# A change to a kernel

A Trainium2 kernel in Tile. Each change is traced through the code before it is run; then its result is given, and at the end why.

## The inputs

From the reference program:

~~~python
D_MODEL = 1024
BATCH = 1
SEQ = 512
DEPTH = 1
N_MIXERS = 2
N_META = 16
N_HEADS = 16
HEAD_DIM = D_MODEL // N_HEADS
N_IDX_HEADS = 8
IDX_DIM = 64
TOPK_MAX = 256
Q_BLOCK = 128
REL_BUCKETS = 32
REL_MAX_DIST = 128
CONV_WIDTH = 31
D_FF = -(-8 * D_MODEL // (3 * 256)) * 256
LN_EPS = 1e-5
DEEPNORM_ALPHA = (2 * DEPTH) ** 0.25
DEEPNORM_BETA = (8 * DEPTH) ** -0.25
N_ATTN_LAYERS = (DEPTH + N_MIXERS - 1) // N_MIXERS
N_CONV_LAYERS = DEPTH // N_MIXERS
ATTN_W = N_HEADS * HEAD_DIM
SPLITS = [ATTN_W, 2 * ATTN_W, 3 * ATTN_W,
          3 * ATTN_W + N_IDX_HEADS * IDX_DIM,
          3 * ATTN_W + N_IDX_HEADS * IDX_DIM + IDX_DIM]
IN_W = SPLITS[-1] + N_IDX_HEADS
kernel_name = "hybrid_dsa_conformer_deepnorm"
_drawn_inputs = setup_inputs
def setup_inputs(seed: int = 0) -> dict:
    key = jax.random.key(seed)
    ks = jax.random.split(key, 24)
    nrm = lambda k, shape, s: jax.random.normal(k, shape, jnp.float32) * s
    D = D_MODEL
    col_scale = jnp.ones((IN_W,), jnp.float32).at[2 * ATTN_W:3 * ATTN_W].set(DEEPNORM_BETA)
    return {
        "x": nrm(ks[0], (BATCH, SEQ, D), 1.0),
        "meta_tokens": nrm(ks[1], (N_META, D), 1.0),
        "rel_bias": nrm(ks[2], (REL_BUCKETS, N_HEADS), 0.5),
        "w_in_attn": nrm(ks[3], (N_ATTN_LAYERS, D, IN_W), D ** -0.5) * col_scale,
        "w_o_attn": nrm(ks[4], (N_ATTN_LAYERS, ATTN_W, D), ATTN_W ** -0.5 * DEEPNORM_BETA),
        "w_pw1": nrm(ks[5], (N_CONV_LAYERS, D, 2 * D), D ** -0.5),
        "b_pw1": nrm(ks[6], (N_CONV_LAYERS, 2 * D), 0.02),
        "w_dw": nrm(ks[7], (N_CONV_LAYERS, CONV_WIDTH, D), CONV_WIDTH ** -0.5),
        "b_dw": nrm(ks[8], (N_CONV_LAYERS, D), 0.02),
        "conv_ln_g": 1.0 + nrm(ks[9], (N_CONV_LAYERS, D), 0.02),
        "conv_ln_b": nrm(ks[10], (N_CONV_LAYERS, D), 0.02),
        "w_pw2": nrm(ks[11], (N_CONV_LAYERS, D, D), D ** -0.5 * DEEPNORM_BETA),
        "b_pw2": nrm(ks[12], (N_CONV_LAYERS, D), 0.02),
        "ln1_g": 1.0 + nrm(ks[13], (DEPTH, D), 0.02),
        "ln1_b": nrm(ks[14], (DEPTH, D), 0.02),
        "ffn_w_gate": nrm(ks[15], (DEPTH, D, D_FF), D ** -0.5),
        "ffn_w_up": nrm(ks[16], (DEPTH, D, D_FF), D ** -0.5),
        "ffn_w_down": nrm(ks[17], (DEPTH, D_FF, D), D_FF ** -0.5 * DEEPNORM_BETA),
        "ln2_g": 1.0 + nrm(ks[18], (DEPTH, D), 0.02),
        "ln2_b": nrm(ks[19], (DEPTH, D), 0.02),
    }
def setup_inputs(seed=0):
    import zlib
    import numpy as np
    out = dict(_drawn_inputs(seed))
    spreads = {}
    factors = {'rel_bias': 2.711, 'ln1_b': 2.746, 'ln2_g': 2.907, 'ln2_b': 2.842}
    for name, (base, spread) in spreads.items():
        noise = np.random.default_rng([zlib.crc32(name.encode()), seed]).standard_normal(out[name].shape)
        drawn = base * np.exp(spread * noise) if base else spread * noise
        out[name] = __import__('jax').numpy.asarray(drawn.astype(out[name].dtype))
    for name, factor in factors.items():
        out[name] = (out[name] * factor).astype(out[name].dtype)
    return out
~~~

## The kernel

This version passes the check below.

~~~python
import math
from contextlib import ExitStack
import numpy as np
import concourse.bass as bass
import concourse.tile as tile
from concourse import mybir
from concourse._compat import with_exitstack
from concourse.masks import make_identity
F32 = mybir.dt.float32
F32R = mybir.dt.float32r
AF = mybir.ActivationFunctionType
ALU = mybir.AluOpType
PSUM = bass.MemoryType.PSUM
P = 128
D = 1024
T = 528
NM = 16
S = 512
NB = 4
KT = D // P
H = 16
HD = 64
NI = 8
DFF = 2816
NF = DFF // P
TOPK = 128
LN_EPS = 1e-5
ALPHA = 2.0 ** 0.25
IDX_SCALE = 8 ** -0.5 * 64 ** -0.5
BIG = 1e30
NONCAUSAL = -3.0e38
TAKEN = -3.3e38
W = [144 + 128 * b for b in range(NB)]
UNIT = 528
TAGS = {"mm": ("mm", 2), "S": ("S", 3), "pt": ("pt", 2), "av": ("av", 1)}
UNITS = {"u": 28, "kq": 14, "lg": 6}
CHUNKS = (3,3,3)
NQ = 8
AHEAD = 2
BY_POOL = 3
SHARE = 640
WARM = 8
PIECES = 2
BESIDE = (0,0,1,1,1,1,1,1)
SKEW = 0
TOP_V, TOP_M, TOP_P = (4.8,1.0,0.6)
FILL0 = (5.3,4.0)
FILL = (2.3,2.0,1.3)
LATER = (2.4,1.4)
FEW = 4
SHARE1 = 128
SHARE2 = (256,256,0,256)
LATE = 3
LATER_K = 4
TAIL = 4
REGIONS = [(1, 0, 0, 0, 272), (3, 0, 272, 0, 240), (0, 1, 0, 0, 144), (3, 1, 144, 240, 288), (2, 2, 0, 0, 400)]
BANK_W = [512, 432, 400]
class Rows:
    PLACE = {0: (0, 0), 1: (0, 144), 2: (1, 0), 3: (2, 0)}
    WIDTH = [416, 400, 528]
    def __init__(self, unit, name, tag="u"):
        self.t = [unit(f"{name}{i}", tag=tag) for i in range(3)]
    def at(self, b, lo, hi):
        i, off = self.PLACE[b]
        return self.t[i][:, off + lo : off + hi]
    def blk(self, b):
        return self.at(b, 0, W[b])
@with_exitstack
def trunk(ctx, tc, a, out):
    nc = tc.nc
    const = ctx.enter_context(tc.tile_pool(name="const", bufs=1))
    wp = ctx.enter_context(tc.tile_pool(name="wp", bufs=1))
    qp = ctx.enter_context(tc.tile_pool(name="qp", bufs=1))
    up = ctx.enter_context(tc.tile_pool(name="up", bufs=1))
    sm = ctx.enter_context(tc.tile_pool(name="sm", bufs=1))
    ps = ctx.enter_context(tc.tile_pool(name="ps", bufs=1, space=PSUM))
    dp = ctx.enter_context(tc.tile_pool(name="dp", bufs=1, space=bass.MemoryType.DRAM))
    def unit(name, dt=F32, tag="u"):
        return up.tile([P, UNIT], dt, name=name, tag=tag, bufs=UNITS[tag])
    def quad(name, n, dt=F32R):
        return qp.tile([P, 4 * UNIT], dt, name=name, tag="q", bufs=NQ)[:, : 4 * n].rearrange("p (j n) -> p j n", j=4)
    def bank(name, tag):
        tag, n = TAGS[tag]
        return ps.tile([P, 512], F32, name=name, tag=tag, bufs=n)
    def small(name, n, bufs=4, dt=F32):
        return sm.tile([P, n], dt, name=name, tag=f"sm{n}", bufs=bufs)
    def act_copy(o, i, scale=1.0):
        nc.scalar.activation(o, i, AF.Copy, scale=scale)
    def sub(eng, o, x, y):
        eng.tensor_tensor(out=o, in0=x, in1=y.bitcast(F32), op=ALU.subtract)
    def raw(name):
        return wp.tile([P, 1056], F32, name=name, tag="wraw", bufs=CHUNKS[0])
    def parted(hi, lo, x, eng):
        act_copy(hi, x)
        sub(eng, lo, x, hi)
    ENG = {"v": nc.vector, "p": nc.gpsimd}
    groups = [
        [("wkw", a["wkw"], 8 * 72, "v")] + [(f"wqi{i}", a["wqi"][i], 1024, "v") for i in range(4)],
        [(f"w{c}{i}", a[f"w{c}"][i], 1024, "p" if i < BY_POOL else "v") for i in range(8) for c in "qk"]
        + [(f"wo{c}", a["wo4"][0, c], 1024, "v") for c in range(4)]
        + [(f"wr{c}", a["wo4"][1, c], 1024, "v") for c in range(4)],
        [(f"w{c}{f}", a[f"w{c}"][f], 1024, e) for f in range(NF) for c, e in (("g", "v" if f else "p"), ("u", "p"))]
        + [(f"wd{th}_{f}", a["wd"][f], 1024, "v") for th in range(2) for f in range(NF - TAIL)],
    ]
    where = {c[0]: (g, i) for g in groups for i, c in enumerate(g)}
    loaded, split, owed = {}, {}, []
    def load(group, i):
        if i < len(group):
            nm, src, n, _ = group[i]
            if nm not in loaded:
                loaded[nm] = raw(f"r_{nm}")[:, :n]
                nc.sync.dma_start(loaded[nm], src)
    def cut(group, i, late=False):
        if i < len(group):
            nm, _, n, eng = group[i]
            if nm not in split:
                load(group, i)
                hi = wp.tile([P, 1024], F32R, name=f"h_{nm}", tag="whi", bufs=CHUNKS[1])[:, :n]
                lo = wp.tile([P, 1024], F32R, name=f"l_{nm}", tag="wlo", bufs=CHUNKS[2])[:, :n]
                act_copy(hi, loaded[nm])
                split[nm] = (hi, lo)
                if late:
                    for e, c0, c1 in ((nc.vector, 0, SHARE), (nc.gpsimd, SHARE, n)):
                        owed.append((e, lo[:, c0:c1], loaded[nm][:, c0:c1], hi[:, c0:c1]))
                else:
                    sub(ENG[eng], lo, loaded[nm], hi)
    def settle(*engs):
        for x in [x for x in owed if not engs or x[0] in engs]:
            sub(*x)
            owed.remove(x)
    def chunk(name):
        group, i = where[name]
        if name not in split:
            cut(group, i)
        settle()
        return split[name]
    def ahead(name, late=False):
        group, i = where[name]
        cut(group, i + 1, late)
        for j in range(2, AHEAD + 2):
            load(group, i + j)
    def rows_load(name, src, tag="u"):
        x = [unit(f"{name}r{k}", tag=tag)[:, :512] for k in range(KT)]
        for k in range(KT):
            nc.sync.dma_start(x[k], src[k])
        return x
    def rows_cut(name, x, k, eng):
        hi, lo = (unit(f"{name}{c}{k}", F32R)[:, :512] for c in "hl")
        parted(hi, lo, x[k], eng)
        return hi, lo
    ctx.enter_context(tc.manual_schedule())
    g_in, g_qk, g_ff = groups
    pieces = {}
    def piece_load(i, z):
        nm, src, n, _ = g_in[i]
        if z == 0:
            pieces[i] = raw(f"r_{nm}")[:, :n]
        n //= PIECES
        nc.sync.dma_start(pieces[i][:, z * n : z * n + n], src[:, z * n : z * n + n])
    def piece_cut(i, z):
        nm, _, n, _ = g_in[i]
        if z == 0:
            split[nm] = [wp.tile([P, 1024], F32R, name=f"{c}_{nm}", tag=f"w{t}", bufs=CHUNKS[j])[:, :n]
                         for j, c, t in ((1, "h", "hi"), (2, "l", "lo"))]
            loaded[nm] = pieces[i]
        n //= PIECES
        parted(*(x[:, z * n : z * n + n] for x in (*split[nm], pieces[i])), nc.vector)
    hq = [(quad(f"hTh{q}", T), quad(f"hTl{q}", T), quad(f"hTr{q}", T, F32)) for q in range(2)]
    hc = [tuple(x[:, k % 4] for x in hq[k // 4]) for k in range(KT)]
    for k in range(KT):
        z, new = k * PIECES // KT, k * PIECES % KT == 0
        if new:
            piece_load(0, z)
        nc.sync.dma_start(hc[k][2], a["hT"][k])
        if new:
            piece_load(1, z)
    hTh, hTl = ([hq[k // 4][i][:, k % 4] for k in range(KT)] for i in range(2))
    ident = const.tile([P, P], F32, name="ident")
    make_identity(nc, ident)
    half_neg = const.tile([P, 1], F32, name="half_neg")
    nc.gpsimd.memset(half_neg, -0.5)
    hm = const.tile([P, KT, 64], F32R, name="hm")
    nc.gpsimd.memset(hm.bitcast(F32), 0.0)
    def mm3(o, terms):
        for i, (lh, ll, rh, rl) in enumerate(terms):
            nc.tensor.matmul(o, lh, rh, start=i == 0, stop=False)
            nc.tensor.matmul(o, lh, rl, start=False, stop=False)
            nc.tensor.matmul(o, ll, rh, start=False, stop=i == KT - 1)
            yield
    def run(steps):
        for _ in steps:
            pass
    def keys(pk, t0, t1, *heads):
        rows = [pk[64 * j : 64 * j + 64, : t1 - t0] for j in range(2)]
        for x, ka in zip(rows, heads):
            act_copy(ka[0:64, t0:t1], x)
        for x, ka in zip(rows, heads):
            sub(nc.vector, ka[64:128, t0:t1], x, ka[0:64, t0:t1])
    def swapped(ka, name):
        kb = unit(name, F32R, "kq")
        nc.sync.dma_start(kb[0:64, :].bitcast(F32), ka[64:128, :].bitcast(F32))
        nc.sync.dma_start(kb[64:128, :].bitcast(F32), ka[0:64, :].bitcast(F32))
        return kb
    def scores(q2, ka, kb, name):
        banks = [bank(f"{name}S{i}", "S") for i in range(3)]
        for b, i, c, k0, n in REGIONS:
            o = banks[i][:, c : c + n]
            nc.tensor.matmul(o, q2[:, b * P : (b + 1) * P], ka[:, k0 : k0 + n], start=True, stop=False)
            nc.tensor.matmul(o, q2[:, b * P : (b + 1) * P], kb[:, k0 : k0 + n], start=False, stop=True)
        return banks
    HALF = ((0, 264), (264, 528))
    def queries(pq, scale, names):
        rows = [pq[64 * j : 64 * j + 64, :] for j in range(2)]
        q2 = [unit(name, F32R, "kq") for name in names]
        for x, q in zip(rows, q2):
            act_copy(q[0:64, :S], x, scale=scale)
        for x, q in zip(rows, q2):
            if scale == 1.0:
                sub(nc.vector, q[64:128, :S], x, q[0:64, :S])
            else:
                nc.vector.scalar_tensor_tensor(
                    q[64:128, :S], x, scale, q[0:64, :S].bitcast(F32), op0=ALU.mult, op1=ALU.subtract
                )
        return q2
    def project(name, n0, n1, o):
        wh, wl = chunk(name)
        return mm3(
            o, [(wh[:, k * P : (k + 1) * P], wl[:, k * P : (k + 1) * P], hTh[k][:, n0:n1], hTl[k][:, n0:n1]) for k in range(KT)]
        )
    def index_queries(i):
        pq = bank(f"p_qi{i}", "mm")
        yield from project(f"wqi{i}", NM, T, pq)
        qi[2 * i : 2 * i + 2] = queries(pq, 1.0, [f"qi{2 * i + j}" for j in range(2)])
    qi = []
    first = index_queries(0)
    warm = bank("warm", "av")
    for _ in range(WARM):
        nc.tensor.matmul(warm[:64, :], hm[:, 0, :], hm.rearrange("p k n -> p (k n)"), start=True, stop=True)
    piece_cut(0, 0)
    wh, wl = (x.rearrange("p (k n) -> p k n", k=KT) for x in split["wkw"])
    ki = unit("ki", F32R, "kq")
    wiT = unit("wiT")
    pk = [bank(f"pki{t0}", "S") for t0, _ in HALF]
    kw = [
        mm3(pk[i][:72, :264], [(wh[:, k, :], wl[:, k, :], hTh[k][:, t0:t1], hTl[k][:, t0:t1]) for k in range(KT)])
        for i, (t0, t1) in enumerate(HALF)
    ]
    for k in range(KT):
        z, new = k * PIECES // KT, k * PIECES % KT == 0
        if new and k:
            piece_cut(0, z)
        parted(*hc[k], nc.vector)
        for x in kw:
            next(x)
        if new:
            piece_cut(1, z)
        for _ in range(BESIDE[k]):
            next(first)
        if k == 0:
            load(g_in, 2)
    cut(g_in, 2)
    load(g_in, 3)
    for i, (t0, t1) in enumerate(HALF):
        act_copy(wiT[64:72, t0:t1], pk[i][64:72, :264], scale=IDX_SCALE)
        keys(pk[i], t0, t1, ki)
    kib = swapped(ki, "kib")
    load(g_in, 4)
    for q in range(2):
        for z in range(2):
            nc.gpsimd.tensor_copy(hm[:, 4 * q : 4 * q + 4, 32 * z : 32 * z + 16], hq[q][z][:, :, 0:16].bitcast(F32))
    wvr = rows_load("wv0", a["wv"][0])
    rel, oneh, rsb = (unit(n, tag="kq") for n in ("rel", "oneh", "rsb"))
    nc.sync.dma_start(rel[:32, :H], a["rel"])
    nc.sync.dma_start(oneh[:32, :384], a["onehot"])
    def bias_rows():
        pr = bank("pr", "av")
        nc.tensor.matmul(pr[:H, :384], rel[:32, :H], oneh[:32, :384], start=True, stop=True)
        act_copy(rsb[:H, :384], pr[:H, :384])
        rdram = dp.tile([H, 384], F32, name="rdram")
        nc.sync.dma_start(rdram, rsb[:H, :384])
        rbig = dp.tile([H, P, 384], F32, name="rbig")
        nc.sync.dma_start(rbig, rdram.rearrange("h (o c) -> h o c", o=1).to_broadcast([H, P, 384]))
        return rbig
    v2 = [quad(f"v{t}", 512) for t in range(NB)]
    v2v = [x.rearrange("p g (h d) -> p (g h) d", d=P) for x in v2]
    vmv = [None, None]
    def value_block(hf, t, wv, meanwhile=0.0):
        pv = bank(f"pv{hf}{t}", "mm")
        ts = slice(NM + P * t, NM + P * (t + 1))
        yield from mm3(pv, ((hTh[k][:, ts], hTl[k][:, ts], *wv[k]) for k in range(KT)))
        if meanwhile:
            top(meanwhile)
        pvv = pv.rearrange("p (h d) -> p h d", d=HD)
        dst = v2v[t][:, 8 * hf : 8 * hf + 8]
        act_copy(dst[:, :, 0:64], pvv)
        sub(nc.vector, dst[:, :, 64:128], pvv, dst[:, :, 0:64])
    def value_meta(hf, wv):
        pm = bank(f"pm{hf}", "mm")
        for k in range(KT):
            wh, wl = wv[k]
            nc.tensor.matmul(pm[:64, :], hm[:, k, :], wh, start=k == 0, stop=False)
            nc.tensor.matmul(pm[:64, :], hm[:, k, :], wl, start=False, stop=k == KT - 1)
            yield
        top(TOP_M)
        vmv[hf] = unit(f"vm{hf}", F32R)[:, :512].rearrange("p (h d) -> p h d", d=P)
        mt, ms = unit(f"mt{hf}", tag="lg"), unit(f"ms{hf}", tag="lg")
        act_copy(mt[0:32, :512], pm[32:64, :])
        nc.vector.tensor_tensor(out=ms[0:32, :512], in0=pm[0:32, :], in1=mt[0:32, :512], op=ALU.add)
        msv = ms[0:32, :512].rearrange("p (h d) -> p h d", d=HD)
        for g in range(2):
            src, dst = msv[:, 4 * g : 4 * g + 4, :], vmv[hf][0:32]
            if g:
                dst = unit(f"mu{hf}", F32R, "lg")[0:32, :512].rearrange("p (h d) -> p h d", d=P)
            act_copy(dst[:, :, 0:64], src)
            nc.gpsimd.tensor_tensor(out=dst[:, :, 64:128], in0=src, in1=dst[:, :, 0:64].bitcast(F32), op=ALU.subtract)
            for r in (64, 96) if g else (32,):
                nc.sync.dma_start(vmv[hf][r : r + 32].bitcast(F32), dst.bitcast(F32))
    score = Rows(unit, "score")
    wv = []
    cut(g_in, 3)
    run(first)
    def between():
        for i in range(1, 4):
            yield from index_queries(i)
        for t in range(2):
            yield from value_block(0, t, wv)
    fill = between()
    for h in range(NI):
        for _ in range(4 if h else 5):
            next(fill)
        banks = scores(qi[h], ki, kib, f"i{h}")
        if h == 0:
            pw = bank("pw", "av")
            for b in range(NB):
                nc.tensor.transpose(
                    pw[:, 8 * b : 8 * b + 8], wiT[64:72, NM + P * b : NM + P * (b + 1)], ident[64:72, 64:72]
                )
            wi = const.tile([P, NB * NI], F32, name="wi")
            nc.vector.tensor_copy(wi, pw[:, : NB * NI])
        relu = [unit(f"relu{h}_{m}", tag="lg") for m in range(3)]
        for m in range(3):
            nc.scalar.activation(relu[m][:, : BANK_W[m]], banks[m][:, : BANK_W[m]], AF.Relu)
        if h == 3:
            rbig = bias_rows()
        if h == 0:
            cut(g_in, 4)
        if h >= 2:
            wv += [rows_cut("wv0", wvr, k, nc.gpsimd) for k in range(len(wv), min(KT, len(wv) + 2))]
        for b, m, c, k0, n in REGIONS:
            src, dst, w = relu[m][:, c : c + n], score.at(b, k0, k0 + n), wi[:, NI * b + h : NI * b + h + 1]
            if h == 0:
                nc.vector.tensor_scalar(dst, src, w, None, op0=ALU.mult)
            else:
                nc.vector.scalar_tensor_tensor(dst, src, w, dst, op0=ALU.mult, op1=ALU.add)
    def causal(rows, b, fill):
        d = rows.at(b, NM + P * b, NM + P * (b + 1))
        nc.gpsimd.affine_select(d, d, [[-1, P]], ALU.is_ge, fill, base=0, channel_multiplier=1)
    least = sm.tile([P, W[0]], F32, name="least")
    mask = score
    bm = Rows(unit, "bm")
    def masked(b):
        if b:
            nc.vector.tensor_scalar(score.blk(b), score.blk(b), -3.2e38, BIG, op0=ALU.is_gt, op1=ALU.mult)
            nc.vector.tensor_copy(bm.at(b, 0, W[b] - 256), mask.at(b, 0, W[b] - 256))
        else:
            nc.vector.tensor_scalar(score.blk(0), least[:, ::-1], -3.2e38, BIG, op0=ALU.is_lt, op1=ALU.mult)
            causal(mask, 0, BIG)
    def top_steps():
        for b in range(NB):
            causal(score, b, NONCAUSAL)
        nc.vector.tensor_scalar(least, score.blk(0)[:, ::-1], -1.0, None, op0=ALU.mult)
        row = [score.blk(b) if b else least for b in range(NB)]
        first = [0] + [SKEW * (b - 1) for b in range(1, NB)]
        rounds = [(W[0] - TOPK) // 8] + [TOPK // 8] * 3
        for r in range(TOPK // 8 + first[-1]):
            blocks = [b for b in range(NB) if first[b] <= r < first[b] + rounds[b]]
            mx = {b: small(f"mx{r}_{b}", 8, bufs=8) for b in blocks}
            for b in blocks:
                nc.vector.max(mx[b], row[b])
                yield W[b] + 60
            for b in blocks:
                nc.vector.match_replace(row[b], mx[b], row[b], TAKEN)
                yield W[b] + 60
            for b in blocks:
                if r == first[b] + rounds[b] - 1:
                    masked(b)
                    yield W[b] + 60
    steps = top_steps()
    budget = [0.0]
    def top(us):
        budget[0] += 960 * us
        while budget[0] > 0:
            cost = next(steps, None)
            if cost is None:
                return
            budget[0] -= cost
    wvr = rows_load("wv1", a["wv"][1], "kq")
    load(g_qk, 0)
    load(g_qk, 1)
    top(TOP_V)
    run(fill)
    cut(g_qk, 0)
    wv0, wv = wv, []
    for t in (2, 3):
        run(value_block(0, t, wv0, TOP_V))
        wv += [rows_cut("wv1", wvr, k, nc.gpsimd) for k in range(2 * t - 4, 2 * t - 2)]
    cut(g_qk, 1)
    run(value_meta(0, wv0))
    Q2, KA, KB = {}, {}, {}
    using = [None]
    def pair(p):
        pq = bank(f"p_q{p}", "mm")
        steps = project(f"wq{p}", NM, T, pq)
        using[0] = f"wq{p}"
        if p < 2:
            ahead(f"wq{p}")
        for k, _ in enumerate(steps):
            if k < KT - 1:
                yield 0.65
        Q2[2 * p], Q2[2 * p + 1] = queries(pq, -0.125, [f"q{2 * p + j}" for j in range(2)])
        yield 0.65
        ka = [unit(f"ka{2 * p + j}", F32R, "kq") for j in range(2)]
        for i, (t0, t1) in enumerate(HALF):
            pk = bank(f"p_k{p}_{i}", "mm")
            steps = project(f"wk{p}", t0, t1, pk[:, :264])
            if i == 0:
                using[0] = f"wk{p}"
                if p < 2:
                    ahead(f"wk{p}")
            for k, _ in enumerate(steps):
                if k < KT - 1:
                    yield 0.33
            keys(pk, t0, t1, *ka)
            if i:
                for j in range(2):
                    KA[2 * p + j], KB[2 * p + j] = ka[j], swapped(ka[j], f"kb{2 * p + j}")
            yield 0.33
    def early(p):
        due = 0.0
        for cost in pair(p):
            due += cost
            if due > 2.6:
                top(TOP_P * due)
                due = 0.0
            if p == 0 and len(wv) < KT:
                wv.append(rows_cut("wv1", wvr, len(wv), nc.gpsimd))
    tzs = {}
    def bias_load(h):
        if h < H:
            tzs[h] = sm.tile([P, 256], F32, name=f"tz{h}", tag="tz", bufs=2)
            nc.sync.dma_start(
                tzs[h], bass.AP(tensor=rbig.tensor, offset=rbig.offset + h * P * 384 + 127, ap=[[383, P], [1, 256]])
            )
    def stream(late=True):
        group, i = g_qk, where[using[0]][1]
        n = sum(c[0] in split for c in group)
        if n < min(i + 3, where["wo3"][1]):
            cut(group, n, late)
            n += 1
        load(group, n)
        load(group, n + 1)
    early(0)
    for t in range(NB):
        run(value_block(1, t, wv, TOP_V))
    run(value_meta(1, wv))
    bias_load(0)
    bias_load(1)
    early(1)
    ahead("wk1")
    cut(g_qk, where["wk2"][1])
    top(1000)
    att = [None] * 8
    def bias(h, order=(1, 0, 3, 2)):
        if h < H:
            for b in order:
                n = min(W[b], 256)
                nc.gpsimd.tensor_tensor(
                    out=bm.at(b, W[b] - n, W[b]), in0=mask.at(b, W[b] - n, W[b]), in1=tzs[h][:, 256 - n :], op=ALU.add
                )
    def logits(h, banks, order):
        lg, mn = Rows(unit, f"lg{h}", "lg"), small(f"mn{h}", 5)
        for i in order:
            b, m, c, k0, n = REGIONS[i]
            init = mn[:, 1:2] if k0 else 3e38
            nc.vector.tensor_tensor_reduce(
                out=lg.at(b, k0, k0 + n), in0=banks[m][:, c : c + n], in1=bm.at(b, k0, k0 + n),
                scale=1.0, scalar=init, op0=ALU.add, op1=ALU.min, accum_out=mn[:, i : i + 1],
            )
        return lg, mn, small(f"den{h}", 4)
    def exps(lg, mn, den, n):
        b, i = ((1, 0), (0, 2), (3, 3), (2, 4))[n]
        nc.scalar.activation(
            lg.blk(b), lg.blk(b), AF.Exp, bias=mn[:, i : i + 1], scale=-1.0, accum_out=den[:, b : b + 1]
        )
    def normalise(h, lg, den, blocks=range(NB)):
        b0, b1 = min(blocks), max(blocks) + 1
        rec = small(f"rec{h}", 4)
        nc.vector.reciprocal(rec[:, b0:b1], den[:, b0:b1])
        for b in blocks:
            nc.gpsimd.tensor_tensor(
                out=lg.blk(b), in0=lg.blk(b), in1=rec[:, b : b + 1].to_broadcast([P, W[b]]), op=ALU.mult
            )
    PLAN = [
        ([(0, b, b * P) for b in range(4)], 512),
        ([(1, b, (b - 1) * P) for b in (1, 2, 3)] + [(3, 3, 384)], 512),
        ([(-1, b, b * P) for b in range(4)], 512),
        ([(2, b, (b - 2) * P) for b in (2, 3)], 256),
    ]
    parts = {}
    def turn(h, lg, n):
        pieces, cols = PLAN[n]
        pt = bank(f"pt{h}_{n}", "pt")
        for j, b, c in pieces:
            if j < 0:
                nc.tensor.transpose(pt[0:32, c : c + P], lg.at(b, 0, 32), ident)
            else:
                nc.tensor.transpose(pt[:, c : c + P], lg.at(b, NM + j * P, NM + (j + 1) * P), ident)
        return pt
    def part(h, n, pt):
        pieces, cols = PLAN[n]
        hi = unit(f"pt{h}_{n}", F32R)
        if pieces[0][0] < 0:
            r = 64 * (h // 4 % 2)
            act_copy(hi[r : r + 32, :cols], pt[0:32, :cols])
            sub(nc.vector, hi[r + 32 : r + 64, :cols], pt[0:32, :cols], hi[r : r + 32, :cols])
            parts[h, n] = (hi[r : r + 64, :cols],)
            return
        lo = hi[:, 256:] if cols == 256 else unit(f"ptl{h}_{n}", F32R)
        act_copy(hi[:, :cols], pt[:, :cols])
        sub(nc.vector, lo[:, :cols], pt[:, :cols], hi[:, :cols])
        parts[h, n] = (hi[:, :cols], lo[:, :cols])
    def values(h):
        r = 64 * (h // 4 % 2)
        av = bank(f"av{h}", "av")
        uses = [(0, 0, 0, 512), (1, 1, 0, 384), (3, 1, 384, 128), (-1, 2, 0, 512), (2, 3, 0, 256)]
        for u, (j, n, c, w) in enumerate(uses):
            lhs = vmv[h // 8][r : r + 64, h % 4, :] if j < 0 else v2v[j][:, h, :]
            pr = parts[h, n]
            for z, x in enumerate(pr):
                nc.tensor.matmul(
                    av[:, 512 - w :], lhs, x[:, c : c + w],
                    start=u == 0 and z == 0, stop=u == 4 and z == len(pr) - 1,
                )
        if att[h // 2] is None:
            att[h // 2] = unit(f"att{h // 2}")
        tmp = unit(f"avt{h}")
        act_copy(tmp[0:64, :S], av[64:128, :])
        o = 64 * (h % 2)
        nc.vector.tensor_tensor(out=att[h // 2][o : o + 64, :S], in0=av[0:64, :], in1=tmp[0:64, :S], op=ALU.add)
    ready = [0]
    athq = []
    ath, atl = [], []
    def halves():
        p = len(ath)
        if p < FEW:
            hi, lo = (unit(f"at{c}{p}", F32R)[:, :S] for c in "hl")
        else:
            if not athq or p == 4:
                athq.append((quad(f"ath{p}", S), quad(f"atl{p}", S)))
            hi, lo = (x[:, p % 4] for x in athq[-1])
        act_copy(hi, att[p][:, :S])
        sub(nc.vector, lo, att[p][:, :S], hi)
        ath.append(hi)
        atl.append(lo)
    def projections():
        for p in range(2, 8):
            yield from pair(p)
        paired.append(True)
        yield from first_outputs()
    po = {}
    def out_terms(hf, k, b):
        bs = slice(b * P, (b + 1) * P)
        if hf == 0:
            wh, wl = (x[:, (k % 2) * 512 : (k % 2) * 512 + 512] for x in chunk(f"wo{k // 2}"))
        else:
            wh, wl = wo1[k]
        for i, (l, r) in enumerate(((ath[k], wh), (ath[k], wl), (atl[k], wh))):
            nc.tensor.matmul(po[hf, b], l[:, bs], r, start=k == 0 and i == 0, stop=k == KT - 1 and i == 2)
    def halved(most=8):
        n = KT if paired else FEW
        for _ in range(most):
            if len(ath) < min(n, ready[0] // 2):
                halves()
    def second_half(c):
        x = loaded[f"wr{c}"]
        if c % 2 == 0:
            woq.append(quad(f"woh{c}", 512))
        hi = woq[-1][:, 2 * (c % 2) : 2 * (c % 2) + 2]
        act_copy(hi.rearrange("p j n -> p (j n)"), x)
        for j in range(2):
            k = 2 * c + j
            lo = unit(f"wol{k}", F32R, "kq" if k < 2 else "lg" if k < 5 else "u")[:, :512]
            sub((nc.gpsimd, nc.vector)[c % 2], lo, x[:, 512 * j : 512 * j + 512], hi[:, j])
            wo1.append((hi[:, j], lo))
        load(g_qk, where[f"wr{c}"][1] + 2)
    def first_outputs():
        for b in range(2):
            po[0, b] = bank(f"po0{b}", "mm")
        for k in range(6):
            if k % 2 == 0:
                using[0] = f"wo{k // 2}"
            while len(ath) <= k:
                yield None
            for b in range(2):
                out_terms(0, k, b)
                yield 0.65
        while not free:
            yield None
        for b in (2, 3):
            po[0, b] = bank(f"po0{b}", "S")
        po[1, 0] = bank("po10", "S")
        for k in range(6):
            for b in (2, 3):
                out_terms(0, k, b)
                yield 0.65
            if k == 1:
                cut(g_qk, where["wo3"][1], True)
                load(g_qk, where["wr1"][1])
            if k > 1:
                second_half(k - 2)
        for k in range(6):
            out_terms(1, k, 0)
            yield 0.65
            if k == 0:
                load(g_ff, 0)
                load(g_ff, 1)
            if k > 3:
                cut(g_ff, k - 4)
        for k in (6, 7):
            while len(ath) <= k:
                yield None
            for b in range(NB):
                out_terms(0, k, b)
                yield 0.65
                if k == 7:
                    residual(0, b)
    paired, free, wo1, woq = [], [], [], []
    y, gb1 = [], {}
    def broadcast(names, tiles):
        for n in names:
            for hf in range(2):
                t = tiles[n, hf] = unit(f"{n}_{hf}", tag="kq")[:, :512]
                nc.sync.dma_start(t, a[n][:, hf * 512 : hf * 512 + 512].to_broadcast([P, 512]))
    def x_load():
        for b in range(NB):
            y.append([unit(f"y{b}{hf}", tag="kq")[:, :512] for hf in range(2)])
            for hf in range(2):
                nc.sync.dma_start(y[b][hf], a["x"][b * P : (b + 1) * P, hf * 512 : hf * 512 + 512])
    stats = [small(f"st{b}", 12) for b in range(NB)]
    def residual(hf, b):
        nc.vector.scalar_tensor_tensor(y[b][hf], y[b][hf], ALPHA, po[hf, b], op0=ALU.mult, op1=ALU.add)
        nc.vector.bn_stats(stats[b][:, 6 * hf : 6 * hf + 6], y[b][hf])
    rest = projections()
    due = [0.0]
    def fill(us):
        due[0] += us
        while due[0] > 0:
            cost = next(rest, None)
            if cost is None:
                return
            due[0] -= cost
    bias(0, (0, 1, 2, 3))
    last = None
    for h in range(H + 1):
        while h < H and h not in KB:
            fill(0.1)
        if h < H:
            banks = scores(Q2[h], KA[h], KB[h], f"a{h}")
        if h == H:
            fill(FILL[2])
        if h:
            t0, t1 = turn(h - 1, last, 0), turn(h - 1, last, 1)
        if h < H:
            now = logits(h, banks, range(5) if h else (2, 0, 4, 1, 3))
            if h:
                bias(h + 1)
            if h == H - 1:
                free.append(True)
                broadcast(("g1", "b1"), gb1)
            bias_load(h + 2)
            if h == 0:
                fill(FILL0[0])
            exps(*now, 0)
        if h:
            part(h - 1, 0, t0)
        if h < H:
            exps(*now, 1)
        if h:
            part(h - 1, 1, t1)
        if 0 < h < H:
            normalise(h, now[0], now[2], (0, 1))
        settle(nc.vector)
        if h < H:
            exps(*now, 2)
            exps(*now, 3)
        if h == 0:
            normalise(h, now[0], now[2])
            bias(1)
            stream()
            fill(FILL0[1])
            stream()
        else:
            fill((LATER if paired else FILL)[0])
        if h:
            t2, t3 = turn(h - 1, last, 2), turn(h - 1, last, 3)
        if 0 < h < H:
            normalise(h, now[0], now[2], (2, 3))
        settle()
        if h:
            part(h - 1, 2, t2)
            part(h - 1, 3, t3)
            halved(2)
        fill((LATER if paired else FILL)[1])
        if h:
            values(h - 1)
            ready[0] = h
        stream()
        if h < H:
            last = now[0]
        if h == H - 2:
            x_load()
    settle()
    halved()
    fill(1000)
    def finish_norm(b, mv, name, gb, g, o, n):
        r, m = small(f"{name}r{b}", 1, bufs=6), small(f"{name}m{b}", 1, bufs=6)
        nc.vector.tensor_scalar(r, mv[:, 1:2], LN_EPS, None, op0=ALU.add)
        nc.gpsimd.tensor_tensor(out=r, in0=r, in1=half_neg, op=ALU.pow)
        nc.gpsimd.tensor_scalar(m, mv[:, 0:1], r, -1.0, op0=ALU.mult, op1=ALU.mult)
        z = y[b][1][:, n:]
        nc.scalar.activation(z, z, AF.Identity, scale=r, bias=m)
        nc.gpsimd.tensor_tensor(out=z, in0=z, in1=gb[g, 1][:, n:], op=ALU.mult)
        nc.gpsimd.tensor_tensor(out=z, in0=z, in1=gb[o, 1][:, n:], op=ALU.add)
        for q, n in ((0, 512), (1, n)):
            if not n:
                continue
            z = y[b][q][:, :n]
            nc.vector.scalar_tensor_tensor(z, z, mv[:, 0:1], gb[g, q][:, :n], op0=ALU.subtract, op1=ALU.mult)
            nc.vector.scalar_tensor_tensor(z, z, r, gb[o, q][:, :n], op0=ALU.mult, op1=ALU.add)
    h1 = [(quad(f"h1h{q}", S), quad(f"h1l{q}", S)) for q in range(2)]
    h1h, h1l = ([h1[k // 4][i][:, k % 4] for k in range(KT)] for i in range(2))
    def norm(b):
        mv = small(f"mv{b}", 2)
        nc.vector.bn_aggr(mv, stats[b])
        finish_norm(b, mv, "n", gb1, "g1", "b1", SHARE1)
    def turn_norm(b):
        for q in range(2):
            pt = bank(f"tz{b}{q}", "pt")
            for i in range(4):
                nc.tensor.transpose(pt[:, i * P : (i + 1) * P], y[b][q][:, i * P : (i + 1) * P], ident)
            ptv = pt.rearrange("p (i n) -> p i n", i=4)
            hi, lo = (x[:, :, b * P : (b + 1) * P] for x in h1[q])
            act_copy(hi, ptv)
            sub(nc.vector, lo, ptv, hi)
    for b in range(NB):
        if b:
            po[1, b] = bank(f"po1{b}", "mm")
        for k in range(0 if b else 6, KT):
            out_terms(1, k, b)
            if b > 1 and k == LATE:
                turn_norm(b - 2)
        residual(1, b)
        norm(b)
        if b == 0:
            load(g_ff, 2)
    hh, hl = [], []
    hq = []
    def widen(nm, o, n0, n1):
        wh, wl = chunk(nm)
        return mm3(
            o[:, n0:n1],
            ((wh[:, k * P : (k + 1) * P], wl[:, k * P : (k + 1) * P], h1h[k][:, n0:n1], h1l[k][:, n0:n1]) for k in range(KT)),
        )
    for f in range(NF):
        pg = [bank(f"p_wg{f}", "mm"), bank(f"p_wu{f}", "S")]
        for n0, n1 in ((0, 2 * P), (2 * P, S)) if f == 0 else ((0, S),):
            for o, nm in zip(pg, (f"wg{f}", f"wu{f}")):
                if n1 == S:
                    ahead(nm)
                for k, _ in enumerate(widen(nm, o, n0, n1)):
                    if n1 < S and k == LATER_K:
                        turn_norm(2 + (nm == "wu0"))
        if f == NF - 1:
            ahead("wd0_0")
        sg = unit(f"sg{f}", tag="lg")[:, :S]
        nc.scalar.activation(sg, pg[0], AF.Silu)
        nc.vector.tensor_tensor(out=sg, in0=pg[1], in1=sg, op=ALU.mult)
        if f < 8:
            if f % 4 == 0:
                hq.append((quad(f"hh{f}", S), quad(f"hl{f}", S)))
            hi, lo = (x[:, f % 4] for x in hq[f // 4])
        else:
            hi, lo = unit(f"hh{f}", F32R)[:, :S], unit(f"hl{f}", F32R)[:, :S]
        act_copy(hi, sg)
        sub(nc.vector, lo, sg, hi)
        hh.append(hi)
        hl.append(lo)
    gb2 = {}
    broadcast(("g2", "b2"), gb2)
    last, kept = [], []
    def keep(f):
        i = (f - 1) // 4
        if f % 4 == 1 and i < TAIL:
            kept.append(raw(f"r_last{i}")[:, :1024])
            nc.sync.dma_start(kept[i], a["wd"][NF - TAIL + i])
        if f % 4 == 3 and i < TAIL:
            if i % 2 == 0:
                last.append((quad(f"wdh{i}", 512), quad(f"wdl{i}", 512)))
                last.append(last[-1])
            hi, lo = last[i] = tuple(
                x[:, 2 * (i % 2) : 2 * (i % 2) + 2].rearrange("p j n -> p (j n)") for x in last[i]
            )
            parted(hi, lo, kept[i], nc.vector)
    for th in range(2):
        outs = [(b, c, c + 512) for b in (2 * th, 2 * th + 1) for c in (0, 512)]
        tags = ("pt", "pt", "av", "S")
        if th:
            outs[3:] = [(3, 512, 768), (3, 768, 1024)]
            tags = ("mm", "mm", "S", "S", "S")
        pd = {o: bank(f"pd{o[0]}{o[1]}", t)[:, : o[2] - o[1]] for o, t in zip(outs, tags)}
        steps = [(f, o) for f in range(NF - TAIL) for o in outs] + [(f, o) for o in outs for f in range(NF - TAIL, NF)]
        done = {}
        for f, o in steps:
            b, c0, c1 = o
            if f < NF - TAIL:
                wh, wl = chunk(f"wd{th}_{f}")
                if o == outs[0]:
                    ahead(f"wd{th}_{f}")
                    if th == 0:
                        keep(f)
            else:
                wh, wl = last[f - NF + TAIL]
                if th == 0 and o == outs[0] and f < NF - 1:
                    i = where["wd1_0"][1] + f - NF + TAIL
                    cut(g_ff, i)
                    load(g_ff, i + 2)
            bs = slice(b * P, (b + 1) * P)
            for i, (l, r) in enumerate(((hh[f], wh), (hh[f], wl), (hl[f], wh))):
                nc.tensor.matmul(
                    pd[o], l[:, bs], r[:, c0:c1], start=f == 0 and i == 0, stop=f == NF - 1 and i == 2
                )
            if f < NF - 1:
                continue
            if b not in done:
                done[b] = (small(f"su{b}", 18, bufs=2), [])
            su, n = done[b]
            z = y[b][c0 // 512][:, c0 % 512 : c0 % 512 + c1 - c0]
            nc.vector.scalar_tensor_tensor(z, z, ALPHA, pd[o], op0=ALU.mult, op1=ALU.add)
            nc.vector.bn_stats(su[:, 6 * len(n) : 6 * len(n) + 6], z)
            n.append(z)
            if c1 < D:
                continue
            mv = small(f"mw{b}", 2)
            nc.vector.bn_aggr(mv, su[:, : 6 * len(n)])
            finish_norm(b, mv, "f", gb2, "g2", "b2", SHARE2[b])
            for q, lo, hi, eng in ((0, 0, 512, nc.sync), (1, 0, SHARE2[b], nc.scalar), (1, SHARE2[b], 512, nc.sync)):
                if lo < hi:
                    eng.dma_start(out[b * P : (b + 1) * P, q * 512 + lo : q * 512 + hi], y[b][q][:, lo:hi])
def _by_column(w, n):
    k = w.shape[0] // P
    return np.ascontiguousarray(w.reshape(k, P, n, P).transpose(2, 1, 0, 3).reshape(n, P, k * P))
def _by_row(w):
    return np.ascontiguousarray(w.reshape(KT, P, 2, 512).transpose(2, 0, 1, 3))
def _onehot():
    m = np.zeros((32, 384), np.float32)
    for i in range(384):
        d = max(255 - i, 0)
        b = d if d < 16 else min(16 + int(math.log(d / 16) / math.log(128 / 16) * 16), 31)
        m[31, i] += 1.0
        m[b, i] -= 1.0
    return m
def kernel(**inputs):
    import concourse.bacc as bacc
    from concourse.bass_utils import run_bass_kernel_spmd
    v = {k: np.asarray(inputs[k]) for k in inputs}
    w = v["w_in_attn"][0]
    h = np.concatenate([v["meta_tokens"], v["x"][0]], axis=0)
    arrays = {
        "hT": h.T.reshape(KT, P, T),
        "x": v["x"][0],
        "rel": v["rel_bias"],
        "onehot": _onehot(),
        "wkw": w[:, 3584:3656].reshape(KT, P, 72).transpose(1, 0, 2).reshape(P, KT * 72),
        "wqi": _by_column(w[:, 3072:3584], 4),
        "wv": _by_row(w[:, 2048:3072]),
        "wq": _by_column(w[:, 0:1024], 8),
        "wk": _by_column(w[:, 1024:2048], 8),
        "wo4": _by_row(v["w_o_attn"][0]).reshape(2, 4, 2, P, 512).transpose(0, 1, 3, 2, 4).reshape(2, 4, P, 1024),
        "wg": _by_column(v["ffn_w_gate"][0], NF),
        "wu": _by_column(v["ffn_w_up"][0], NF),
        "wd": v["ffn_w_down"][0].reshape(NF, P, D),
        "g1": v["ln1_g"],
        "b1": v["ln1_b"],
        "g2": v["ln2_g"],
        "b2": v["ln2_b"],
    }
    nc = bacc.Bacc("TRN2", target_bir_lowering=False, num_devices=1)
    feed, aps = {}, {}
    for name, x in arrays.items():
        x = np.ascontiguousarray(x)
        feed[f"in_{name}"] = x
        aps[name] = nc.dram_tensor(f"in_{name}", x.shape, mybir.dt.from_np(x.dtype), kind="ExternalInput").ap()
    out = nc.dram_tensor("out", (S, D), F32, kind="ExternalOutput").ap()
    with tile.TileContext(nc, schedule_with_timeline_sim=True) as tc:
        trunk(tc, aps, out)
    r = run_bass_kernel_spmd(nc, [feed], core_ids=[0])
    return r.results[0]["out"].reshape(1, S, D)
~~~

## The check

Each version is built for the chip and then run in the instruction-level simulator with its race detector on. The run must end, and the outputs must be finite and agree with the reference within bounds. A version can fail by a data race, a semaphore race, a deadlock, NaN or inf, wrong values, a read of memory that it has not written, or a refusal by the build. The simulator fills memory that was never written with NaN and refuses most reads of bytes that still belong to an earlier tile. Tile gives a tile its slot at its first write; tiles of one tag take their slots in the order in which the code first writes them, while other ready work may be reordered; a deadlock over slots is found when the kernel is built. The race detector takes semaphore waits and drains, with what follows from them, as order. Queue order serves between TensorE's matmuls and transposes, except in the row-tile case below; on another engine it does not order a compute instruction's write after an earlier compute instruction's read, whatever the distance. It also counts as data races, when nothing orders them, two engines on one PSUM bank and 32-partition quadrant, reads included; two matmuls from different row tiles of one tiling mode into one bank and quadrant; and two Pool instructions in which different Q7 cores both read or both write the same 16 partitions, the cores being counted from each operand's start partition. A wait on an engine's compute instruction covers its earlier compute instructions. Most reads of SBUF or PSUM bytes last written under another tensor's name are refused, padding included.

## Change 1, to the kernel above

~~~diff
--- before.py
+++ after.py
@@ -33,7 +33,10 @@
 W = [144 + 128 * b for b in range(NB)]
 UNIT = 528
 TAGS = {"mm": ("mm", 2), "S": ("S", 3), "pt": ("pt", 2), "av": ("av", 1)}
-UNITS = {"u": 28, "kq": 14, "lg": 6}
+UNITS = {"u": 27, "kq": 14}
+LGW, LGN = 1600, 2
+LG_AT = {0: 0, 3: 272, 1: 800, 2: 1072}
+META = (0, 3, 1, 2)
 CHUNKS = (3,3,3)
 NQ = 8
 AHEAD = 2
@@ -55,6 +58,16 @@
 TAIL = 4
 REGIONS = [(1, 0, 0, 0, 272), (3, 0, 272, 0, 240), (0, 1, 0, 0, 144), (3, 1, 144, 240, 288), (2, 2, 0, 0, 400)]
 BANK_W = [512, 432, 400]
+class Logits:
+    def __init__(self, x):
+        self.x = x
+    def at(self, b, lo, hi):
+        return self.x[:, LG_AT[b] + lo : LG_AT[b] + hi]
+    def blk(self, b):
+        return self.at(b, 0, W[b])
+    def meta(self):
+        rows = self.x.rearrange("p (r c) -> p r c", r=2)[:, :, :544]
+        return rows.rearrange("p r (s c) -> p r s c", s=2)[:, :, :, :NM]
 class Rows:
     PLACE = {0: (0, 0), 1: (0, 144), 2: (1, 0), 3: (2, 0)}
     WIDTH = [416, 400, 528]
@@ -77,6 +90,15 @@
     dp = ctx.enter_context(tc.tile_pool(name="dp", bufs=1, space=bass.MemoryType.DRAM))
     def unit(name, dt=F32, tag="u"):
         return up.tile([P, UNIT], dt, name=name, tag=tag, bufs=UNITS[tag])
+    def wide(name, dt=F32):
+        return up.tile([P, LGW], dt, name=name, tag="lg", bufs=LGN)
+    thirds = []
+    def third(name, dt=F32):
+        if not thirds or thirds[-1][1] == 3 or thirds[-1][2] != dt:
+            thirds.append([wide(name, dt), 0, dt])
+        x, i, _ = thirds[-1]
+        thirds[-1][1] += 1
+        return x[:, i * UNIT : (i + 1) * UNIT]
     def quad(name, n, dt=F32R):
         return qp.tile([P, 4 * UNIT], dt, name=name, tag="q", bufs=NQ)[:, : 4 * n].rearrange("p (j n) -> p j n", j=4)
     def bank(name, tag):
@@ -177,6 +199,10 @@
     hTh, hTl = ([hq[k // 4][i][:, k % 4] for k in range(KT)] for i in range(2))
     ident = const.tile([P, P], F32, name="ident")
     make_identity(nc, ident)
+    diag = const.tile([P, S], mybir.dt.bfloat16, name="diag")
+    nc.gpsimd.memset(diag, 0.0)
+    for g, b in enumerate(META):
+        nc.gpsimd.memset(diag[32 * g : 32 * g + 32, b * P : (b + 1) * P], 1.0)
     half_neg = const.tile([P, 1], F32, name="half_neg")
     nc.gpsimd.memset(half_neg, -0.5)
     hm = const.tile([P, KT, 64], F32R, name="hm")
@@ -302,19 +328,19 @@
             nc.tensor.matmul(pm[:64, :], hm[:, k, :], wl, start=False, stop=k == KT - 1)
             yield
         top(TOP_M)
-        vmv[hf] = unit(f"vm{hf}", F32R)[:, :512].rearrange("p (h d) -> p h d", d=P)
-        mt, ms = unit(f"mt{hf}", tag="lg"), unit(f"ms{hf}", tag="lg")
+        mt, ms = third(f"mt{hf}"), third(f"ms{hf}")
         act_copy(mt[0:32, :512], pm[32:64, :])
         nc.vector.tensor_tensor(out=ms[0:32, :512], in0=pm[0:32, :], in1=mt[0:32, :512], op=ALU.add)
         msv = ms[0:32, :512].rearrange("p (h d) -> p h d", d=HD)
+        vmv[hf] = []
         for g in range(2):
-            src, dst = msv[:, 4 * g : 4 * g + 4, :], vmv[hf][0:32]
-            if g:
-                dst = unit(f"mu{hf}", F32R, "lg")[0:32, :512].rearrange("p (h d) -> p h d", d=P)
+            x = unit(f"vm{hf}{g}", F32R)[:, :512]
+            src, dst = msv[:, 4 * g : 4 * g + 4, :], x[0:32].rearrange("p (h d) -> p h d", d=P)
             act_copy(dst[:, :, 0:64], src)
             nc.gpsimd.tensor_tensor(out=dst[:, :, 64:128], in0=src, in1=dst[:, :, 0:64].bitcast(F32), op=ALU.subtract)
-            for r in (64, 96) if g else (32,):
-                nc.sync.dma_start(vmv[hf][r : r + 32].bitcast(F32), dst.bitcast(F32))
+            for r in (16, 32, 64):
+                nc.sync.dma_start(x[r : 2 * r].bitcast(F32), x[0:r].bitcast(F32))
+            vmv[hf].append(x.rearrange("p (h d) -> p h d", d=P))
     score = Rows(unit, "score")
     wv = []
     cut(g_in, 3)
@@ -337,7 +363,7 @@
                 )
             wi = const.tile([P, NB * NI], F32, name="wi")
             nc.vector.tensor_copy(wi, pw[:, : NB * NI])
-        relu = [unit(f"relu{h}_{m}", tag="lg") for m in range(3)]
+        relu = [third(f"relu{h}_{m}") for m in range(3)]
         for m in range(3):
             nc.scalar.activation(relu[m][:, : BANK_W[m]], banks[m][:, : BANK_W[m]], AF.Relu)
         if h == 3:
@@ -478,7 +504,7 @@
                     out=bm.at(b, W[b] - n, W[b]), in0=mask.at(b, W[b] - n, W[b]), in1=tzs[h][:, 256 - n :], op=ALU.add
                 )
     def logits(h, banks, order):
-        lg, mn = Rows(unit, f"lg{h}", "lg"), small(f"mn{h}", 5)
+        lg, mn = Logits(wide(f"lg{h}")), small(f"mn{h}", 5)
         for i in order:
             b, m, c, k0, n = REGIONS[i]
             init = mn[:, 1:2] if k0 else 3e38
@@ -503,38 +529,45 @@
     PLAN = [
         ([(0, b, b * P) for b in range(4)], 512),
         ([(1, b, (b - 1) * P) for b in (1, 2, 3)] + [(3, 3, 384)], 512),
-        ([(-1, b, b * P) for b in range(4)], 512),
         ([(2, b, (b - 2) * P) for b in (2, 3)], 256),
     ]
-    parts = {}
+    parts, metas = {}, {}
+    def meta_parts(h, lg):
+        x = metas[h] = sm.tile([P, P], F32R, name=f"mh{h}", tag="mh", bufs=1)
+        xv = x.rearrange("p (r s t j) -> p r s t j", r=2, s=2, t=2)
+        act_copy(xv[:, :, :, 0, :], lg.meta())
+        nc.vector.tensor_tensor(
+            out=xv[:, :, :, 1, :], in0=lg.meta(), in1=xv[:, :, :, 0, :].bitcast(F32), op=ALU.subtract
+        )
     def turn(h, lg, n):
         pieces, cols = PLAN[n]
         pt = bank(f"pt{h}_{n}", "pt")
         for j, b, c in pieces:
-            if j < 0:
-                nc.tensor.transpose(pt[0:32, c : c + P], lg.at(b, 0, 32), ident)
-            else:
-                nc.tensor.transpose(pt[:, c : c + P], lg.at(b, NM + j * P, NM + (j + 1) * P), ident)
+            nc.tensor.transpose(pt[:, c : c + P], lg.at(b, NM + j * P, NM + (j + 1) * P), ident)
+        if n == 2:
+            nc.tensor.transpose(pt[:, cols : cols + P], metas[h].bitcast(F32), ident)
         return pt
     def part(h, n, pt):
         pieces, cols = PLAN[n]
         hi = unit(f"pt{h}_{n}", F32R)
-        if pieces[0][0] < 0:
-            r = 64 * (h // 4 % 2)
-            act_copy(hi[r : r + 32, :cols], pt[0:32, :cols])
-            sub(nc.vector, hi[r + 32 : r + 64, :cols], pt[0:32, :cols], hi[r : r + 32, :cols])
-            parts[h, n] = (hi[r : r + 64, :cols],)
-            return
         lo = hi[:, 256:] if cols == 256 else unit(f"ptl{h}_{n}", F32R)
         act_copy(hi[:, :cols], pt[:, :cols])
         sub(nc.vector, lo[:, :cols], pt[:, :cols], hi[:, :cols])
         parts[h, n] = (hi[:, :cols], lo[:, :cols])
+        if n == 2:
+            x = unit(f"bd{h}", F32R)[:, :S]
+            nc.vector.tensor_tensor(
+                out=x.rearrange("p (b q) -> p b q", q=P),
+                in0=pt[:, cols : cols + P].rearrange("p (o q) -> p o q", o=1).to_broadcast([P, NB, P]),
+                in1=diag.rearrange("p (b q) -> p b q", q=P),
+                op=ALU.mult,
+            )
+            parts[h, 3] = (x,)
     def values(h):
-        r = 64 * (h // 4 % 2)
         av = bank(f"av{h}", "av")
-        uses = [(0, 0, 0, 512), (1, 1, 0, 384), (3, 1, 384, 128), (-1, 2, 0, 512), (2, 3, 0, 256)]
+        uses = [(0, 0, 0, 512), (1, 1, 0, 384), (3, 1, 384, 128), (2, 2, 0, 256), (-1, 3, 0, 512)]
         for u, (j, n, c, w) in enumerate(uses):
-            lhs = vmv[h // 8][r : r + 64, h % 4, :] if j < 0 else v2v[j][:, h, :]
+            lhs = vmv[h // 8][h // 4 % 2][:, h % 4, :] if j < 0 else v2v[j][:, h, :]
             pr = parts[h, n]
             for z, x in enumerate(pr):
                 nc.tensor.matmul(
@@ -589,7 +622,7 @@
         act_copy(hi.rearrange("p j n -> p (j n)"), x)
         for j in range(2):
             k = 2 * c + j
-            lo = unit(f"wol{k}", F32R, "kq" if k < 2 else "lg" if k < 5 else "u")[:, :512]
+            lo = (third(f"wol{k}", F32R) if 2 <= k < 5 else unit(f"wol{k}", F32R, "kq" if k < 2 else "u"))[:, :512]
             sub((nc.gpsimd, nc.vector)[c % 2], lo, x[:, 512 * j : 512 * j + 512], hi[:, j])
             wo1.append((hi[:, j], lo))
         load(g_qk, where[f"wr{c}"][1] + 2)
@@ -682,6 +715,7 @@
                 fill(FILL0[0])
             exps(*now, 0)
         if h:
+            meta_parts(h - 1, last)
             part(h - 1, 0, t0)
         if h < H:
             exps(*now, 1)
@@ -702,13 +736,12 @@
         else:
             fill((LATER if paired else FILL)[0])
         if h:
-            t2, t3 = turn(h - 1, last, 2), turn(h - 1, last, 3)
+            t2 = turn(h - 1, last, 2)
         if 0 < h < H:
             normalise(h, now[0], now[2], (2, 3))
         settle()
         if h:
             part(h - 1, 2, t2)
-            part(h - 1, 3, t3)
             halved(2)
         fill((LATER if paired else FILL)[1])
         if h:
@@ -782,7 +815,7 @@
                         turn_norm(2 + (nm == "wu0"))
         if f == NF - 1:
             ahead("wd0_0")
-        sg = unit(f"sg{f}", tag="lg")[:, :S]
+        sg = third(f"sg{f}")[:, :S]
         nc.scalar.activation(sg, pg[0], AF.Silu)
         nc.vector.tensor_tensor(out=sg, in0=pg[1], in1=sg, op=ALU.mult)
         if f < 8:
~~~

### Trace

1. Hunks in order.
 - Constants: `UNITS` drops "u" from 28 to 27 and loses "lg". `LGW, LGN = 1600, 2`, `LG_AT` and `META` are added.
 - `Logits`: one 1600-column tile per head, with a four-piece meta view.
 - `wide`/`third`: tag "lg" becomes two slots of 6400 bytes, and `third` hands out three 528-column pieces of each.
 - `diag`: bf16 [128, 512], one full Pool memset and four of 32 partitions.
 - `value_meta`: `mt`/`ms` become thirds; one u unit per head group of four, copied to rows 16, 32 and 64 by DMA.
 - `relu`: thirds.
 - `logits`: `Logits(wide(...))`.
 - `PLAN`, `meta_parts`, `turn`, `part`, `values`: meta probabilities as a [128,128] tile "mh", transposed into pt columns 256:384, spread by `diag` into unit `bd`.
 - `second_half`: wol2..4 become F32R thirds.
 - Loop: `meta_parts` added, `t3` removed.
 - FFN: `sg` becomes a third.

2. Space. The u tag loses 2112 bytes per partition. lg goes from 6×2112 = 12672 to 2×6400 = 12800. diag adds 1024 and mh adds 512. Net: -2112+128+1024+512 = -448 bytes. SBUF does not grow.

3. `Logits` layout. W = 144, 272, 400, 528. Block 0 covers 0..144, block 3 covers 272..800, block 1 covers 800..1072, block 2 covers 1072..1472. Nothing overlaps and 1472 < 1600. `meta()` splits 1600 as 2×800, keeps 544 and splits that as 2×272, so the pieces start at 0, 272, 800, 1072: blocks 0, 3, 1, 2, which is `META`. `REGIONS` writes every column that `blk` and `meta` read. Closed.

4. Are the meta sums right? `mh` column is 32g + 16t + j, with t=0 hi and t=1 lo, and both halves are written before the transpose. After `nc.tensor.transpose(pt[:, cols : cols + P], metas[h].bitcast(F32), ident)`, row 32g+16t+j holds block META[g]'s probability, and `diag` keeps only that block's columns. On the weight side, `hm` columns 16..32 and 48..64 are zero, so `ms` rows 0..16 hold values. The DMAs double 0:16 to 32, 64 and 128 rows, so each row has value j as hi and lo. The products sum over K=128 to (hi+lo)·v. `uses` keeps start on the 512-wide u=0 and stop on u=4, z=0. pt uses 256+128 = 384 of 512 columns. Closed.

5. Operands. `bd` is a VectorE product of one PSUM input and one SBUF input; the Trainium skill's PSUM page allows at most one tensor input from PSUM, and the output is 4-byte in SBUF. `meta_parts` uses three free dims. No Pool instruction is given PSUM. Closed.

6. Lifetimes in lg. `lg{h}` takes the slot of `lg{h-2}`, whose last read is `turn(h - 1, last, 2)` one iteration earlier. Relus: three per head fill one wide. `mt0`, `ms0`, `mt1` share a wide and `ms1` opens another; both are finished before lg0 and lg1. Then `wol2` has dtype F32R and opens a new wide in lg14's slot. By the costs, `second_half(1)` comes around h = 16, after lg14's turn 2 at h = 15. `sg0` opens an F32 wide after lg15 is read out. `mh` has one slot, released by turn 2 before the next `meta_parts`. Closed.

7. Pool memsets of `diag`. The full memset writes partitions 32..47 with core 2; `diag[32:64]` starts at partition 32, so counted from its start core 0 writes them. Is there a wait? The bytes overlap, so Tile has a write-after-write dependency, but whether it becomes a semaphore wait on the same engine is not printed. The later `half_neg` memset shares partitions but no bytes. This stays possible, not certain, and would show only in the simulator.

8. Does 27 suffice for u in the value phase? At t=3 the live units are wv0 hi/lo 16, score 3, and wv1 hi/lo for k=0..3, 8: 27 exactly. wiT is already read by the transposes at h=0, the raw wv0 rows by their cuts, and bm is not yet written. `vm00` and `vm01` come after the pm matmuls that read wv0 last, so slots return. Closed.

9. u in attention. At h = 12: score 3, bm 3, at halves 8, att4 and att5 2, vm10 and vm11 2, parts of head 11 (pt0, ptl0, pt1, ptl1, pt2, bd) 6, avt 1: 25. It fits in 27. The parts' readers come earlier in code than the next head's writes. Closed.

10. u in the FFN. For `f < 8`, hi and lo go to quads. Otherwise `hi, lo = unit(f"hh{f}", F32R)[:, :S], unit(f"hl{f}", F32R)[:, :S]`. NF = 2816/128 = 22, so f runs 8..21: 14 trips of two units each. Trip f=8 holds 2, f=14 holds 14, f=20 holds 26, and at f=21 `hh21` is the 27th and `hl21` the 28th. Can one of the earlier 27 be released first?

11. Readers of those units are the down projections: `for th in range(2)` over f, with `l[:, bs]` from `hh[f]` and `hl[f]`. th=0 reads blocks 0 and 1, th=1 reads blocks 2 and 3, so every unit is still needed in th=1. hh8's last read is a th=1 matmul. Before th=1 come th=0's last steps, which include f=21 and read `hl[21]`. TensorE runs matmuls in program order, as the skill's TensorE page states, and the schedule is `tc.manual_schedule()`.

12. Thus `sub(nc.vector, lo, sg, hi)` at f=21 needs a slot freed by a th=1 matmul; that matmul is behind a th=0 matmul reading `hl21`; and that one needs the sub. The cycle is closed. The old count of 28 held exactly these 28 units. The hunk near the FFN changes only `sg`, and `if f < 8` stands below it as context, so nothing moves a pair elsewhere. Other u units (att, wol5..7) can only make it tighter.

13. Weighing. The layout, the meta arithmetic and lg hold. The Pool memset question of step 7 is open, but would be met only when the simulator runs. The shortage of one u slot is certain on every schedule that keeps the code order, and a slot deadlock is found when the kernel is built, before any simulation. The forecast is a deadlock at `hl21`.

Verdict before the run: it deadlocks (chance of passing: 3 in 100).

### Result

The version deadlocked.

~~~text
DeadlockException: Deadlock detected!
Tile r_last0_5339 (needed by I-5340, InstDMACopy from kernel.py::838) is waiting for a slot of tag 'wraw' of pool 'wp' (bufs=3); all of that tag's slots are held by r_wd0_2_5270, r_wd0_3_5300, r_wd0_4_5337.
Tile hl21_5306 (needed by I-5308, InstTensorTensor from kernel.py::112) is waiting for a slot of tag 'u' of pool 'up' (bufs=27); all of that tag's slots are held by hh10_4547, hh11_4615, hh12_4684, hh13_4752, hh14_4820, hh15_4889, hh16_4957, hh17_5025, hh18_5094, hh19_5162, hh20_5230, hh21_5305, hh8_4410, hh9_4479, hl10_4548, hl11_4616, hl12_4685, hl13_4753, hl14_4821, hl15_4890, hl16_4958, hl17_5026, hl18_5095, hl19_5163, hl20_5231, hl8_4411, hl9_4480.
If the tiles on a line above must be live at the same time, raise bufs= for their tag or give some of them another tag.
  line 937, in kernel: with tile.TileContext(nc, schedule_with_timeline_sim=True) as tc:
~~~

## Trying a fix

Steps 10 to 12 found this fault. The message's 27 holders of tag 'u' are hh8 to hh21 and hl8 to hl20, and hl21 waits. The r_last0 line likely follows, since weight subtractions queue on VectorE behind that of hl21. A repair can give one of the 28 another tag; "kq" has room.

~~~diff
--- before.py
+++ after.py
@@ -824,5 +824,5 @@
             hi, lo = (x[:, f % 4] for x in hq[f // 4])
         else:
-            hi, lo = unit(f"hh{f}", F32R)[:, :S], unit(f"hl{f}", F32R)[:, :S]
+            hi, lo = unit(f"hh{f}", F32R)[:, :S], unit(f"hl{f}", F32R, "kq" if f == NF - 1 else "u")[:, :S]
         act_copy(hi, sg)
         sub(nc.vector, lo, sg, hi)
~~~

Tag u then holds 14 + 13 = 27 units. In kq, y takes 8 and gb1 4; wol0 and wol1 are read out before the FFN, so hl21 is the 13th. The four gb2 units reuse the spare slot and those of gb1, whose readers precede them: 8 + 4 + 1 = 13 of 14 at the end. SBUF does not grow. The main risk is hidden until simulation: the Pool memsets of diag, where different cores write the same partitions. Chance of passing: 66 in 100.

The patched version passed the check.

The run confirms that moving `hl21` to "kq" removes the deadlock, and that the `diag` memsets, feared in the forecast, pass the check unchanged; the patched version was not run on a chip. The patch cures the fault by giving the tile a slot. It keeps all of the change and spends one spare "kq" slot, so one more of the `g2`/`b2` loads takes over a slot of `g1`/`b1`. `hh21` could have moved instead.

## Why change 1 failed

The rule is the one by which Tile hands out slots: tiles of one tag that are alive together need a slot each, and when the release of every slot of the tag stands behind the waiting tile's own readers, none comes free. It comes from the slot counts in the code, and the build's message reports the result. Before the change, the tag had exactly as many slots as the FFN keeps alive, with none to spare.

On a chip. The build stops while the instructions are being ordered, so no program exists and nothing reaches a chip.

The trace in hindsight. The forecast was right. Steps 10 to 12 decided it. The trace did not foresee the second waiting tile, which is likely downstream. Step 6 rested on estimated costs for the time of `second_half(1)`, and step 7 on unprinted builder behaviour about a same-engine wait. The build's message names no shortage of lg or of earlier u tiles, which agrees with steps 6, 8 and 9. The Pool memsets on `diag` doubted in step 7 stand unchanged in the patched version, which passed, so the check accepts them.

To carry over. When a change lowers a tag's `bufs`, count that tag's live tiles in every phase that uses it, including phases the diff leaves untouched, and check whether the last tile's slot is freed only by work that stands behind that tile's own readers.
